# A change to a kernel

A Trainium2 kernel in raw Bass. Each change is traced through the code before it is run; then its result is given, and at the end why.

## The inputs

From the reference program:

~~~python
D_MODEL = 1024
BATCH = 1
SEQ = 512
DEPTH = 1
ROPE_THETA = 500000.0
NORM_EPS = 1e-6
BLOCK_Q = 128
MLA_HEADS = 8
MLA_NOPE_DIM = 64
MLA_ROPE_DIM = 32
MLA_QK_DIM = MLA_NOPE_DIM + MLA_ROPE_DIM
MLA_V_DIM = 64
MLA_Q_RANK = 384
MLA_KV_RANK = 256
MLA_WIDTH = MLA_HEADS * MLA_V_DIM
DIFF_HEADS = 4
DIFF_HEAD_DIM = 64
DIFF_V_DIM = 2 * DIFF_HEAD_DIM
DIFF_ROT_DIM = DIFF_HEAD_DIM // 4
DIFF_QK_WIDTH = DIFF_HEADS * 2 * DIFF_HEAD_DIM
DIFF_WIDTH = DIFF_HEADS * DIFF_V_DIM
N_BRANCHES = 2
IN_SIZES = (MLA_Q_RANK, MLA_KV_RANK, MLA_ROPE_DIM, DIFF_QK_WIDTH, DIFF_QK_WIDTH, DIFF_WIDTH, N_BRANCHES * D_MODEL)
IN_WIDTH = MLA_Q_RANK + MLA_KV_RANK + MLA_ROPE_DIM + 2 * DIFF_QK_WIDTH + DIFF_WIDTH + N_BRANCHES * D_MODEL
FFN_HIDDEN = ((-(-8 * D_MODEL // 3) + 255) // 256) * 256
CHUNK = 64
EPS = 1e-6
ATT_HEADS = 16
ATT_KV_HEADS = 2
HEAD_DIM = 64
ATT_GROUP = ATT_HEADS // ATT_KV_HEADS
ATT_WIDTH = ATT_HEADS * HEAD_DIM
KV_WIDTH = ATT_KV_HEADS * HEAD_DIM
def setup_inputs(seed=0):
    out = dict(first_inputs(seed))
    for name, value in second_inputs(seed + 1).items():
        if name != "x":
            out[name + "_2"] = value
    return out
def setup_inputs(seed=0):
    import zlib
    import numpy as np
    out = dict(_drawn_inputs(seed))
    spreads = {}
    factors = {'norm_mix_g': 3.063,
     'b_gate': 3.195,
     'mla_q_norm_g': 8.0,
     'mla_kv_norm_g': 8.0,
     'diff_lambda_k1': 8.0,
     'diff_lambda_q2': 8.0,
     'diff_subln_g': 6.647,
     'norm_ffn_g': 3.972,
     'norm_final_g': 2.842,
     'norm_g_2': 3.021,
     'b_merge_2': 24.562,
     'att_sinks_2': 64.0,
     'sg_b_2': 2.905,
     'sg_ln_g_2': 8.0,
     'sg_ln_b_2': 29.666}
    for name, (base, spread) in spreads.items():
        noise = np.random.default_rng([zlib.crc32(name.encode()), seed]).standard_normal(out[name].shape)
        drawn = base * np.exp(spread * noise) if base else spread * noise
        out[name] = __import__('jax').numpy.asarray(drawn.astype(out[name].dtype))
    for name, factor in factors.items():
        out[name] = (out[name] * factor).astype(out[name].dtype)
    return out
~~~

## The kernel

This version passes the check below. Parts that the changes do not touch are left out, as marked.

~~~python
import math
from contextlib import ExitStack
import concourse.bass as bass
from concourse import mybir
ALU = mybir.AluOpType
ACT = mybir.ActivationFunctionType
AX = mybir.AxisListType
F32 = mybir.dt.float32
F32R = mybir.dt.float32r
I32 = mybir.dt.int32
P = 128
S = 512
TT = S // P
D = 1024
KD = D // P
UNIT = 2048
EPS = 1e-6
NEG = -1e30
MH, MN, MR, MV = 8, 64, 32, 64
MQ = MN + MR
QR, KVR = 384, 256
LAT = QR + KVR + MR
DH, DD, DV = 4, 64, 128
FF = 2816
KF = FF // P
LAMBDA_INIT = 0.8 - 0.6 * math.exp(0.0)
AH, AG, AD = 16, 2, 64
CHUNK = 64
ROWS = [("norm_mix_g", 8), ("b_gate", 16), ("mla_q_norm_g", 3), ("mla_kv_norm_g", 2), ("diff_subln_g", 1),
# ... lines 30 to 33 left out
NROWS = sum(c for _, c in ROWS)
COUNTS = [("lat", 3), ("dv", 2), ("qn", 2), ("qp", 1), ("kn", 2), ("mv", 1), ("dk", 2), ("dq", 2),
# ... lines 36 to 38 left out
U0 = {}
_u = 0
for _n, _c in COUNTS:
    U0[_n] = _u
    _u += _c
NU = _u
GATE_B = [U0["gate_b"]] + [U0["merge"] + i for i in (0, 2, 4)]
MRG_D = [U0["merge"] + i for i in (1, 3, 5, 6)]
DOWN_K = (4, 4, 4, 4, 4, 2)
WIDE = {"lat": 2, "mv": 1, "dv": 2, "out": 2, "down": 6, "vs": 2, "wo": 2}
GROUP, PLACE, FULL = [], [], {}
# ... lines 50 to 63 left out
def group_of(u):
    return GROUP[u]
def window_head(i, e):
    return 4 * (i // 2) + i % 2 + 2 * e
ACT_FREED = ([group_of(U0[n]) + i for n in ("dk", "dq") for i in range(2)]
             + [group_of(U0[n]) + i for n in ("za", "ga", "gs") for i in range(4)])
LAG = 3
# ... lines 71 to 75 left out
        def step_of(n):
            return next(p for p in range(len(weights)) if self.cuts[p + 1] > n)
# ... lines 78 to 82 left out
            for m in range(2):
                self.banks.setdefault(step_of(n0 + (m + 1) * n // 2 - 1) + 1, []).append((first + i, m))
    def started(self, p):
        return self.starts.get(p, ())
    def pieces(self, p):
        a, b = self.cuts[p], self.cuts[p + 1]
        return [(self.first + i, max(a, n0) - n0, min(b, n0 + n) - n0)
                for i, (n0, n) in enumerate(zip(self.begins, self.per)) if a < b and n0 < b and a < n0 + n]
MLA_STEPS = 4 * MH + LAG
MLA_STREAM = Stream(U0["dk"], [48] * 4, [0, 0, 2] + [(5, 4, 2, 4)[p % 4] for p in range(3, 4 * MH)] + [5] * LAG)
SPLIT_AT = {12 + i: [(0, i)] for i in range(4)}
SPLIT_AT.update({18 + i: [(1, i)] for i in range(4)})
SPLIT_AT.update({25 + i: [(2, i)] for i in range(4)})
SPLIT_AT[MLA_STEPS] = [(3, i) for i in range(4)]
DIFF_STEPS = 4 * DH + LAG + 4
DIFF_STREAM = Stream(U0["gate_m"] + 1, [24, 48, 24, 48, 24, 48, 24, 48],
                     [2] * 4 * DH + [4] * LAG + [5, 5, 5, 0])
WIN_PIECES = 32
WIN_STEPS = WIN_PIECES + LAG + 2
WIN_STREAM = Stream(U0["zs"], [48] * 4, [1] * WIN_STEPS)
def act_freed(g, m):
    return 2 * sum(a < g for a in ACT_FREED) + m + 1
def dve_freed(g, m):
    return 2 * (g - sum(a < g for a in ACT_FREED)) + m + 1
def scaled_when(t, n, by_dve, by_act):
    d, a = 3 * (n - 1), 2 * (n - 1)
    return (((by_dve, d + 1),), ((by_act, a + 1),), ((by_dve, d + 2),), ((by_dve, d + 3), (by_act, a + 2)))[t]
def freed(u, m):
    return dve_freed(group_of(u) + m // 2, m % 2)
def first_full(g):
    return FULL[g, 0][1]
def build(nc, A):
    with ExitStack() as ctx:
        def sem(name):
            return ctx.enter_context(nc.semaphore(name))
        def sems(names):
            return [sem(n) for n in names.split()]
        def keep(name, shape, dt=F32):
            return ctx.enter_context(nc.sbuf_tensor(name, shape, dt))
        def overlay(*tensors):
            with ExitStack() as sub:
                return [sub.enter_context(nc.sbuf_tensor(n, s, d)) for n, s, d in tensors]
# ... lines 125 to 137 left out
        xr_b = keep("xr_b", [P, S])
        rope2 = keep("rope2", [P, 2, S])
        tmp = keep("tmp", [P, 2, S])
        (rope_m, rope_d, pt, dq) = overlay(("rope_m", [P, 2, S], F32), ("rope_d", [P, 2, S], F32), ("pt", [P, 2, S], F32),
                                           ("dq", [P, 2, S], F32))
        (p2, o_sb, o_sq) = overlay(("p2", [P, 2, S], F32), ("o_sb", [P, S], F32), ("o_sq", [P, S], F32))
# ... lines 144 to 147 left out
        (qm, km, vm, dk, dv, om_hi, om_lo, prob, qd) = overlay(
            ("qm", [P, MH, S], F32), ("km", [P, MH, S], F32), ("vm", [P, TT, MH * MV], F32), ("dk", [P, DH, S], F32),
            ("dv", [P, TT, S], F32), ("om_hi", [P, 4, S], F32R), ("om_lo", [P, 4, S], F32R), ("prob", [P, 4, S], F32),
            ("qd", [P, 2 * DH, S], F32R))
        (kd_hi, kd_lo, gates, _, od) = overlay(
            ("kd_hi", [P, 2 * DH, S], F32R), ("kd_lo", [P, 2 * DH, S], F32R), ("gates", [P, 8, S], F32),
            ("pad_od", [P, 16, S], F32), ("od", [P, DH, 2, S], F32R))
        (gates_b,) = overlay(("gates_b", [P, 8, S], F32))
        (_, mg_hi, mg_lo) = overlay(("pad_mg", [P, 24, S], F32), ("mg_hi", [P, KD, S], F32R), ("mg_lo", [P, KD, S], F32R))
# ... lines 157 to 162 left out
        with ExitStack() as b2:
            def b2keep(name, shape, dt=F32):
                return b2.enter_context(nc.sbuf_tensor(name, shape, dt))
            def b2share(*tensors):
                with ExitStack() as sub:
                    return [sub.enter_context(nc.sbuf_tensor(n, s, d)) for n, s, d in tensors]
# ... lines 169 to 177 left out
            at_lo = b2keep("at_lo", [P, KD, S], F32R)
            sgb_b = b2keep("sgb_b", [P, 8, P])
            lng_b = b2keep("lng_b", [P, D])
            lnb_b = b2keep("lnb_b", [P, D])
            wg_t = b2keep("wg_t", [P, 8, P])
        ps_mm = ctx.enter_context(nc.psum_tensor("ps_mm", [P, 4, S], F32))
        ps_s = ctx.enter_context(nc.psum_tensor("ps_s", [P, 2, S], F32))
        ps_t = ctx.enter_context(nc.psum_tensor("ps_t", [P, S], F32))
        ps_o = ctx.enter_context(nc.psum_tensor("ps_o", [P, S], F32))
        def side_bank(k):
            return (ps_s[:, 0, :], ps_s[:, 1, :], ps_t[:, :], ps_o[:, :])[k % 4]
        at = [0]
        def cut(n):
            at[0] += n
            assert at[0] <= 384
            return small[:, at[0] - n:at[0]]
        ssq, var, rstd, newton = cut(16), cut(16), cut(16), cut(16)
        part = cut(32)
        nmax, rsum, rinv = cut(8), cut(8), cut(8)
# ... lines 197 to 209 left out
        first_bank_full, bank_free, bank_free_act = sems("first_bank_full bank_free bank_free_act")
# ... lines 211 to 225 left out
        d_swapped, d_roped, qd_hi_made, qd_lo_made, kd_hi_made, kd_lo_made = sems(
            "d_swapped d_roped qd_hi_made qd_lo_made kd_hi_made kd_lo_made")
# ... lines 228 to 235 left out
        merged, merged_hi, merged_lo, silu_made, h_made, h_hi_made, h_lo_made = sems(
            "merged merged_hi merged_lo silu_made h_made h_hi_made h_lo_made")
# ... lines 238 to 248 left out
        def chunks(ap):
            return ap.rearrange("a (k p) n -> p (a k) n", p=P)
# ... lines 251 to 256 left out
        C_DQ, C_DK, C_DV = LAT, LAT + 512, LAT + 1024
        C_G = LAT + 1536
# ... lines 259 to 268 left out
            def wide(m, c, at, ks=(4, 4)):
                k0 = sum(ks[:at])
                return m[:, k0:k0 + ks[at], c:c + 512], ks[at], 512
# ... lines 272 to 305 left out
        def slot(t, s, k, w):
            return t[:, s, 0:k * w].rearrange("p (k n) -> p k n", k=k)
        block = ctx.enter_context(nc.Block())
        @block.sync
        def _(sp):
            def load(u, s, src, k, w):
                dst = slot(stage, s, k, w)
                if len(src.shape) == 4:
                    dst = dst.rearrange("p k (h e) -> p k h e", h=src.shape[2])
                    for kk in range(k):
                        sp.dma_start(dst[:, kk], src[:, kk]).then_inc(w_landed[s], 16)
                else:
                    sp.dma_start(dst, src).then_inc(w_landed[s], 16)
            def straight(u):
                if u >= 2:
                    sp.wait_ge(w_lo_made, u - 1)
                load(u, u % 2, *unit_source(u))
            xv = A["x"].rearrange("a (t p) d -> p (a t) d", p=P)
            src0, k0, w0 = unit_source(0)
            def first_part(kk):
                sp.dma_start(slot(stage, 0, k0, w0)[:, kk, :], src0[:, kk, :]).then_inc(first_landed[kk], 16)
            for t in range(TT):
                sp.dma_start(x_in[:, t, :], xv[:, t, :]).then_inc(x_landed[t], 16)
                if t == 0:
                    first_part(0)
            first_part(1)
            first_part(2)
            first_part(3)
            sp.dma_start(freq, A["rope_freq"]).then_inc(freq_landed, 16)
            sp.dma_start(pos_i[:, :], A["positions"].broadcast_to([P, S])).then_inc(pos_landed, 16)
            straight(1)
            for i, name in enumerate(("diff_lambda_q1", "diff_lambda_k1", "diff_lambda_q2", "diff_lambda_k2")):
                sp.dma_start(lamv[:, i, :], A[name].broadcast_to([P, DD])).then_inc(lam_landed, 16)
            sp.dma_start(sinkb, A["att_sinks_2"].broadcast_to([P, AH])).then_inc(sink_landed, 16)
            for u in range(2, U0["out"]):
                straight(u)
            sp.wait_ge(od_made, DH)
            sp.wait_ge(diff_pv_done, 4 * DH)
            for t in range(TT):
                sp.dma_start(res[:, t, :], xv[:, t, :]).then_inc(res_landed, 16)
            for u in range(U0["out"], U0["ffn"]):
                straight(u)
            u0 = U0["ffn"]
            with sp.Fori(0, KF // 2) as j:
                for h, wv in enumerate((w_gate, w_up)):
                    lo_due = sp.snap(j * 2 + (u0 + h - 1))
                    c0 = sp.snap(j * 256)
                    sp.wait_ge(w_lo_made, lo_due)
                    s = (u0 + h) % 2
                    sp.dma_start(slot(stage, s, 8, 256), wv[:, :, bass.ds(c0, 256)]).then_inc(w_landed[s], 16)
            sp.dma_start(gf_b[:, :], A["norm_final_g"].rearrange("(a d) -> a d", a=1).broadcast_to([P, D])
                         ).then_inc(gf_landed, 16)
            for u in range(U0["down"], U0["q2"]):
                straight(u)
            for u in range(U0["q2"], NU):
                if u == U0["za"] + 1:
                    sp.dma_start(wg_in[:, :, :], A["sg_w_2"].rearrange("a g i j -> i (a g) j")).then_inc(wg_landed, 16)
                if u == U0["u2"] + 2:
                    sp.wait_ge(win_pv_done, WIN_PIECES)
                    sp.wait_ge(a_turned, 8)
                    sp.dma_start(sgb_b[:, :, :].rearrange("p g i -> p (g i)"),
                                 A["sg_b_2"].rearrange("a g i -> a (g i)").broadcast_to([P, D])
                                 ).then_inc(sgb_landed, 16)
                    sp.dma_start(lng_b[:, :], A["sg_ln_g_2"].broadcast_to([P, D])).then_inc(ln_landed, 16)
                    sp.dma_start(lnb_b[:, :], A["sg_ln_b_2"].broadcast_to([P, D])).then_inc(ln_landed, 16)
                if u == U0["wo"]:
                    sp.wait_ge(vs_normed, TT)
                    sp.dma_start(lng_b[:, :], A["final_g_2"].rearrange("(a d) -> a d", a=1).broadcast_to([P, D])
                                 ).then_inc(fg_landed, 16)
                straight(u)
            ov = A["out"].rearrange("a (t p) d -> p (a t) d", p=P)
            for t in range(TT):
                for done, count in scaled_when(t, 1, fin_made, fin_made_act):
                    sp.wait_ge(done, count)
                sp.dma_start(ov[:, t, :], res[:, t, :]).then_inc(out_written, 16)
            sp.wait_ge(out_written, 16 * TT)
        def landed_count(u):
            def dmas(v):
                return 0 if v == 0 else 3 if U0["qn"] <= v < U0["kn"] else 2 if U0["kn"] <= v < U0["dk"] else 1
            return 16 * sum(dmas(v) for v in range(u % 2, u + 1, 2))
        @block.gpsimd
        def _(pool):
# ... lines 388 to 404 left out
            G = nc.gpsimd
            linked = [4]
            def linked_after(ins):
                linked[0] += 1
                ins.then_inc(pool_chain, 1)
                pool.wait_ge(pool_chain, linked[0])
# ... lines 411 to 439 left out
        def _(act):
            for name, n in ROWS:
                act.dma_start(rows[ROW0[name]:ROW0[name] + n, :], A[name].rearrange("a (r p) -> (a r) p", p=P)
                              ).then_inc(rows_landed if ROW0[name] else first_row_landed, 16)
            def hi(u):
                s = u % 2
                src, k, w = unit_source(u)
                act.wait_ge(w_landed[s], landed_count(u))
                if u >= 2:
                    act.wait_ge(w_used, u - 1)
                nc.scalar.activation(w_hi[:, s, 0:k * w], stage[:, s, 0:k * w], ACT.Copy).then_inc(w_hi_made, 1)
            def bank(u, b):
                g, m = group_of(u) + b // 2, b % 2
                by, count = FULL[g, m]
                if by == "first":
                    act.wait_ge(first_bank_full, count)
                else:
                    act.wait_ge(w_used, count)
                return ps_mm[:, 2 * (g % 2) + m, :]
            def hi_half(u, h):
                s = u % 2
                src, k, w = unit_source(u)
                act.wait_ge(w_landed[s], landed_count(u))
                if u >= 2:
                    act.wait_ge(w_used, u - 1)
                n = k * w // 2
                ins = nc.scalar.activation(w_hi[:, s, h * n:(h + 1) * n], stage[:, s, h * n:(h + 1) * n], ACT.Copy)
                if h:
                    ins.then_inc(w_hi_made, 1)
            def squares(src, out, acc, signal):
                nc.scalar.activation(out, src, ACT.Square, accum_out=acc).then_inc(signal, 1)
            def norm_hi_chunk(row, base, k):
                act.wait_ge(norm_turned, base + k + 1)
                nc.scalar.activation(act_hi[:, k, :], side_bank(k), ACT.Copy,
                                     scale=col[:, ROW0[row] + k:ROW0[row] + k + 1]).then_inc(norm_hi, 1)
            def norm_hi_chunks(row, base):
                for k in range(KD):
                    norm_hi_chunk(row, base, k)
            def gate_bank(u, m, c):
                g = (gates, gates_b)[c // 8][:, c % 8, :]
                act.wait_ge(bank_free, freed(u, m))
                nc.scalar.activation(g, g, ACT.Tanh, scale=0.5,
                                     bias=hcol[:, ROW0["b_gate"] + c:ROW0["b_gate"] + c + 1]).then_inc(gates_made, 1)
            def diff_bank(u, m):
                n = 2 * (u - U0["dk"]) + m
                if n < DH:
                    nc.scalar.activation(dk[:, n, :], bank(u, m), ACT.Copy).then_inc(bank_free_act, 1)
                else:
                    if n >= DH + 2:
                        act.wait_ge(qd_lo_made, 2 * (n - DH - 1))
                    nc.scalar.activation(dq[:, n % 2, :], bank(u, m), ACT.Copy, scale=DD ** -0.5
                                         ).then_inc(bank_free_act, 1)
            def diff_q_hi(hd):
                act.wait_ge(d_roped, DH + hd + 1)
                for e in range(2):
                    rr = slice(e * DD, e * DD + DD)
                    nc.scalar.activation(qd[rr, 2 * hd + e, :], dq[rr, hd % 2, :], ACT.Copy).then_inc(qd_hi_made, 1)
            def diff_k_hi(hd, piece):
                e = piece // 2
                half = (piece % 2) ^ e
                act.wait_ge(d_roped, hd + 1)
                act.wait_ge(s_full, 8 * hd + 8)
                nc.scalar.activation(kd_hi[half * DD:half * DD + DD, 2 * hd + e, :], dk[e * DD:e * DD + DD, hd, :],
                                     ACT.Copy).then_inc(kd_hi_made, 1)
            def scale_tiles(out, src, c0=0, signal=norm_scaled_act):
                for t, n in ((1, D), (3, D // 2)):
                    nc.scalar.activation(out[:, t, 0:n], src[:, t, 0:n], ACT.Copy, scale=rstd[:, c0 + t:c0 + t + 1]
                                         ).then_inc(signal, 1)
            def half_scale(m, made, out, src, signal):
                act.wait_ge(rstd_made, made)
                t, n = ((1, D), (3, D // 2))[m]
                nc.scalar.activation(out[:, t, 0:n], src[:, t, 0:n], ACT.Copy, scale=rstd[:, t:t + 1]
                                     ).then_inc(signal, 1)
            def part_squares(i, t, kind, src, out, signal):
                c = 8 * kind + 4 * i + t
                squares(src[:, t, 512 * i:512 * i + 512], out, part[:, c:c + 1], signal)
# ... lines 516 to 518 left out
            for t in range(TT):
# ... lines 520 to 523 left out
                nc.scalar.activation(act_hi[:, 0, t * P:(t + 1) * P], ps_mm[:, t, 0:P], ACT.Copy,
                                     scale=col[:, 0:1]).then_inc(first_hi if t < TT - 1 else norm_hi, 1)
            for k in range(1, 4):
                cc = slice(512 * k, 512 * k + 512)
# ... lines 528 to 540 left out
            def sincos(n, tab):
                act.wait_ge(angle_ready, n + 1)
                nc.scalar.activation(tab[:, 1, :], tab[:, 0, :], ACT.Sin).then_inc(act_chain, 1)
                act.wait_ge(act_chain, 2 * n + 1)
                nc.scalar.activation(tab[:, 0, :], tab[:, 0, :], ACT.Abs).then_inc(act_chain, 1)
                act.wait_ge(act_chain, 2 * n + 2)
                nc.scalar.activation(tab[:, 0, :], tab[:, 0, :], ACT.Sin, scale=-1.0, bias=halfpi
                                     ).then_inc(sincos_made, 1)
            def latent_squares(n, t, a, b):
                act.wait_ge(norm_squared, TT)
                if n:
                    act.wait_ge(lat_squared, n)
                squares(lat[:, t, a:b], tmp[:, 0, 0:b - a], ssq[:, 4 * (n // 4) + t:4 * (n // 4) + t + 1], lat_squared)
# ... lines 554 to 570 left out
            def spread_q(h):
                if h % 4 == 0:
                    act.wait_ge(qp_roped, h // 4 + 1)
                nc.scalar.activation(qm[MN:MQ, h, :], prob[32 * (h % 4):32 * (h % 4) + 32, 2 + h // 4, :],
                                     ACT.Copy).then_inc(q_spread, 1)
            for u in range(U0["qn"] + 1, U0["dk"] + 1):
                hi(u)
                v = u - 1
                if v < U0["qp"] or U0["kn"] <= v < U0["mv"]:
                    dst, i, scale = (qm, v - U0["qn"], MQ ** -0.5) if v < U0["qp"] else (km, v - U0["kn"], 1.0)
                    for m in range(2):
                        nc.scalar.activation(dst[0:MN, 4 * i + 2 * m + 1, :], bank(v, m)[MN:P, :],
                                             ACT.Copy, scale=scale).then_inc(nope_kept, 1)
                if v == U0["kn"] + 1 or v == U0["mv"]:
                    for h in range(2 * (v - U0["kn"]) - 2, 2 * (v - U0["kn"])):
# ... lines 586 to 588 left out
            NP = 4 * MH
            for p in range(MLA_STEPS + 3):
                if p > LAG and (p - LAG - 1) % 4 == 3 and p - LAG - 1 < NP:
                    h = (p - LAG - 1) // 4
                    rr = slice((h % 2) * MV, (h % 2) * MV + MV)
                    act.wait_ge(pv_done, p - LAG)
                    nc.scalar.activation(om_hi[rr, h // 2, :], ps_o[rr, :], ACT.Copy).then_inc(o_hi_made, 1)
                if LAG <= p < NP + LAG:
                    q = p - LAG
                    n = P * (q % 4 + 1)
                    act.wait_ge(t_full, q + 1)
                    if q >= 2:
                        act.wait_ge(pv_done, q - 1)
                    nc.scalar.activation(pt[:, q % 2, 0:n], ps_t[:, 0:n], ACT.Copy).then_inc(pt_made, 1)
                if p < NP:
                    n = P * (p % 4 + 1)
# ... lines 605 to 607 left out
                    if p >= 4:
                        act.wait_ge(t_full, p - 3)
                    nc.scalar.activation(prob[:, p % 4, 0:n], ps_s[:, p % 2, 0:n], ACT.Exp,
                                         bias=nmax[:, p % 4:p % 4 + 1],
                                         accum_out=rsum[:, p % 4:p % 4 + 1]).then_inc(exp_made, 1)
                if p < 2:
                    spread_q(4 + 2 * p)
                    spread_q(5 + 2 * p)
                for u, m in MLA_STREAM.banks.get(p, ()):
                    diff_bank(u, m)
                for u, m in MLA_STREAM.banks.get(p - 2, ()):
                    if u >= U0["dq"]:
                        diff_q_hi(2 * (u - U0["dq"]) + m)
                for hd, piece in SPLIT_AT.get(p, ()):
                    diff_k_hi(hd, piece)
                for h in range(2):
                    for u in MLA_STREAM.started(p - 1 - h):
                        hi_half(u + 1, h)
                if p == MLA_STEPS + 1:
                    hi(U0["gate_m"] + 1)
            for m in range(2):
                gate_bank(U0["gate_m"], m, m)
            NP = 4 * DH
            for p in range(DIFF_STEPS + 1):
                hd, r = (p - LAG - 4) // 4, (p - LAG - 4) % 4
                if 0 <= hd < DH and r == 0:
                    act.wait_ge(diff_pv_done, 4 * hd + 4)
                    act.wait_ge(diff_rinv_made, hd + 1)
                    if hd:
                        act.wait_ge(o_turned, hd)
                    for t in range(TT):
                        c = 4 * (hd % 2) + t
                        nc.scalar.activation(o_sb[:, t * P:(t + 1) * P], ps_o[:, t * P:(t + 1) * P], ACT.Copy,
                                             scale=diff_rinv[:, c:c + 1]).then_inc(o_copied, 1)
                if 0 <= hd < DH and r == 3:
                    act.wait_ge(o_turned, hd + 1)
# ... lines 644 to 646 left out
                if LAG <= p < NP + LAG:
# ... lines 648 to 650 left out
                    if q >= 2:
                        act.wait_ge(diff_pv_done, q - 1)
                    nc.scalar.activation(pt[:, q % 2, 0:n], ps_t[:, 0:n], ACT.Copy).then_inc(diff_pt_made, 1)
                if p < NP:
                    n = P * (p % 4 + 1)
# ... lines 656 to 670 left out
                    i = u - U0["gate_m"]
                    if u >= U0["gate_b"]:
                        gate_bank(u, m, 8 + m)
                    elif i % 2 == 0:
                        gate_bank(u, m, i + m)
                for u in DIFF_STREAM.started(p):
                    hi(u + 1)
            def merge_hi(c):
                act.wait_ge(merged, c + 1)
                nc.scalar.activation(mg_hi[:, c, :], gates[:, c, :], ACT.Copy, scale=0.5).then_inc(merged_hi, 1)
            for i in range(1, 4):
                hi(GATE_B[i] + 1)
                for m in range(2):
                    gate_bank(GATE_B[i], m, 8 + 2 * i + m)
                hi(MRG_D[i - 1] + 1)
                if i < 3:
                    for m in range(2):
                        merge_hi(2 * i - 2 + m)
            hi(MRG_D[3] + 1)
            for c in range(4, 8):
                merge_hi(c)
            def hi_at(u, s, count, k, w):
                act.wait_ge(w_landed[s], count)
                act.wait_ge(w_used, u - 1)
                nc.scalar.activation(w_hi[:, s, 0:k * w], stage[:, s, 0:k * w], ACT.Copy).then_inc(w_hi_made, 1)
            uf = U0["ffn"]
            gf = group_of(uf)
            lc = {uf % 2: landed_count(uf - 2) + 16, (uf + 1) % 2: landed_count(uf - 1) + 16}
            def ffn_squares(n, t):
                act.wait_ge(bank_free, freed(U0["out"] + 2 * n + 1, t))
                if t >= 2 or n:
                    act.wait_ge(norm_squared, TT + 4 * n + t - 1)
                part_squares(n, t, 0, res, tmp[:, t % 2, :], norm_squared)
# ... lines 704 to 758 left out
            def z_bank(u, m):
                if u > U0["zs"]:
                    act.wait_ge(bank_free, freed(u - 1, m))
                nc.scalar.activation(tmp[:, m, :], bank(u, m), ACT.Tanh, scale=0.5
                                     ).then_inc(z_tanh, 1)
# ... lines 764 to 773 left out
            NP = WIN_PIECES
# ... lines 775 to 830 left out
            def sig_bank(u, m, dst, c, row):
                nc.scalar.activation(dst[:, c, :], bank(u, m), ACT.Sigmoid,
                                     bias=col[:, row:row + 1]).then_inc(bank_free_act, 1)
# ... lines 834 to 868 left out
        def _(dve):
            V = nc.vector
            chain = [0]
            def link(ins):
                chain[0] += 1
                ins.then_inc(dve_chain, 1)
                return chain[0]
            def after(n):
                dve.wait_ge(dve_chain, n)
            def lo(u):
                s = u % 2
                src, k, w = unit_source(u)
                dve.wait_ge(w_hi_made, u + 1)
                V.tensor_tensor(w_lo[:, s, 0:k * w], stage[:, s, 0:k * w], w_hi[:, s, 0:k * w].bitcast(F32),
                                ALU.subtract).then_inc(w_lo_made, 1)
            def lo_half(u, h):
                s = u % 2
                src, k, w = unit_source(u)
                dve.wait_ge(w_hi_made, u + 1)
                n = k * w // 2
                ins = V.tensor_tensor(w_lo[:, s, h * n:(h + 1) * n], stage[:, s, h * n:(h + 1) * n],
                                      w_hi[:, s, h * n:(h + 1) * n].bitcast(F32), ALU.subtract)
                if h:
                    ins.then_inc(w_lo_made, 1)
            def bank(u, b):
                g, m = group_of(u) + b // 2, b % 2
                by, count = FULL[g, m]
                if by == "first":
                    dve.wait_ge(first_bank_full, count)
                else:
                    dve.wait_ge(w_used, count)
                return ps_mm[:, 2 * (g % 2) + m, :]
# ... lines 901 to 913 left out
            def rsqrt(n, scale, made=None, c0=0):
                after(link(V.tensor_scalar(var[:, c0:c0 + n], ssq[:, c0:c0 + n], scale, EPS, ALU.mult, ALU.add)))
                rsqrt_of(n, made, c0)
            def add_parts(kinds=1):
                after(link(V.tensor_reduce(ssq[:, 0:4 * kinds],
                                           part[:, 0:8 * kinds].rearrange("p (c i t) -> p c t i", c=kinds, i=2),
                                           AX.X, ALU.add)))
            def half_norm(m, signal, due, made, out, src, scaled):
                dve.wait_ge(signal, due)
                after(link(V.tensor_reduce(ssq[:, 2 * m:2 * m + 2],
                                           part[:, 0:8].rearrange("p (i t) -> p t i", i=2)[:, 2 * m:2 * m + 2, :],
                                           AX.X, ALU.add)))
                rsqrt(2, 1.0 / D, made, 2 * m)
                for t, n in (((0, 0),), ((2, 0), (3, D // 2)))[m]:
                    V.tensor_scalar(out[:, t, n:D], src[:, t, n:D], rstd[:, t:t + 1], None, ALU.mult
                                    ).then_inc(scaled, 1)
            def norm_lo_chunk(row, base, k):
                dve.wait_ge(norm_hi, base + k + 1)
                V.scalar_tensor_tensor(out=act_lo[:, k, :], in0=side_bank(k),
                                       scalar=col[:, ROW0[row] + k:ROW0[row] + k + 1],
                                       in1=act_hi[:, k, :].bitcast(F32), op0=ALU.mult, op1=ALU.subtract
                                       ).then_inc(norm_lo, 1)
            def norm_lo_chunks(row, base):
                for k in range(KD):
                    norm_lo_chunk(row, base, k)
            def token_rows(ap, w):
                return ap[:, 0:2 * w].rearrange("p (t n) -> p t n", t=2)
# ... lines 941 to 947 left out
            def scale_tiles(out, src, c0=0, signal=norm_scaled):
                for t, n in ((0, 0), (2, 0), (3, D // 2)):
                    V.tensor_scalar(out[:, t, n:D], src[:, t, n:D], rstd[:, c0 + t:c0 + t + 1], None, ALU.mult
                                    ).then_inc(signal, 1)
# ... lines 952 to 997 left out
            def keep_latents(u):
                for t in range(TT):
                    r = rstd[:, 12 + t:13 + t]
                    if u == 1:
                        V.tensor_scalar(lat[:, t, 0:512], bank(u, t), r, None, ALU.mult).then_inc(bank_free, 1)
                    else:
                        ins = V.tensor_scalar(lat[:, t, 512:LAT], token_rows(bank(u, t // 2), LAT - 512)[:, t % 2, :], r, None,
                                              ALU.mult)
                        if t % 2:
                            ins.then_inc(bank_free, 1)
# ... lines 1008 to 1048 left out
            for t in range(TT):
                V.tensor_scalar(dv[:, t, :], bank(U0["dv"] + 1, t), rstd[:, 12 + t:13 + t], None, ALU.mult
                                ).then_inc(bank_free, 1)
            dve.wait_ge(kpe_spread, MH)
            def rope_bank(u, m, dst, tab, swap, scale=1.0, signal=None, count=None):
                src = bank(u, m)
                t = tmp[:, m, :]
# ... lines 1056 to 1062 left out
                if signal is not None:
                    V.tensor_tensor(dst, dst, t, ALU.add).then_inc(signal, 1)
                    dve.wait_ge(signal, count)
                else:
# ... lines 1067 to 1085 left out
                        V.tensor_copy(km[0:MN, 4 * i + 2 * m, :], src[0:MN, :]).then_inc(bank_free, 1)
            for t in range(TT):
                V.tensor_copy(vm[:, t, :], bank(U0["mv"], t)).then_inc(bank_free, 1)
            def diff_q_lo(hd):
                for e in range(2):
                    rr, other = slice(e * DD, e * DD + DD), slice((1 - e) * DD, (1 - e) * DD + DD)
                    dve.wait_ge(qd_hi_made, 2 * hd + e + 1)
                    V.tensor_tensor(qd[other, 2 * hd + e, :], dq[rr, hd % 2, :], qd[rr, 2 * hd + e, :].bitcast(F32),
                                    ALU.subtract).then_inc(qd_lo_made, 1)
            def diff_k_lo(hd, piece):
                e = piece // 2
                half = (piece % 2) ^ e
                rr = slice(e * DD, e * DD + DD)
                dve.wait_ge(kd_hi_made, 4 * hd + 2 * e + 1)
                V.tensor_tensor(kd_lo[half * DD:half * DD + DD, 2 * hd + e, :], dk[rr, hd, :],
                                kd_hi[rr, 2 * hd + e, :].bitcast(F32), ALU.subtract).then_inc(kd_lo_made, 1)
            NP = 4 * MH
            for p in range(MLA_STEPS + 3):
                if p < NP:
# ... lines 1105 to 1120 left out
                    b = q % 4
                    dve.wait_ge(exp_made, q + 1)
                    after(link(V.reciprocal(rinv[:, b:b + 1], rsum[:, b:b + 1])))
                    V.tensor_scalar(prob[:, b, 0:n], prob[:, b, 0:n], rinv[:, b:b + 1], None, ALU.mult
                                    ).then_inc(p_ready, 1)
                if p < 2:
                    lo_half(U0["dk"], p)
                for u, m in MLA_STREAM.banks.get(p, ()):
                    n = 2 * (u - U0["dk"]) + m
                    dve.wait_ge(bank_free_act, act_freed(group_of(u), m))
                    if n >= 2:
                        dve.wait_ge(d_roped, n - 1)
                    V.stream_shuffle(tmp[:, n % 2, :], dk[:, n, :] if n < DH else dq[:, n % 2, :], swap8
                                     ).then_inc(d_swapped, 1)
                for u, m in MLA_STREAM.banks.get(p - 2, ()):
                    if u >= U0["dq"]:
                        diff_q_lo(2 * (u - U0["dq"]) + m)
                for hd, piece in SPLIT_AT.get(p, ()):
                    diff_k_lo(hd, piece)
                for h in range(2):
                    for u in MLA_STREAM.started(p - 3 - h):
                        lo_half(u + 1, h)
                if p == MLA_STEPS + 1:
                    lo(U0["gate_m"] + 1)
            def gate_norm(u, m, c):
                V.tensor_tensor((gates, gates_b)[c // 8][:, c % 8, :], bank(u, m), xr_b[:, :], ALU.mult
                                ).then_inc(bank_free, 1)
            def gated(u, m, c):
                dve.wait_ge(gates_made, c + 1)
                g = (gates, gates_b)[c // 8][:, c % 8, :]
                V.scalar_tensor_tensor(out=g, in0=g, scalar=1.0, in1=bank(u, m),
                                       op0=ALU.add, op1=ALU.mult).then_inc(bank_free, 1)
            for m in range(2):
                gate_norm(U0["gate_m"], m, m)
            dve.wait_ge(lam_exp, 1)
            after(link(V.tensor_tensor(neglam, lexp[:, 1:2], lexp[:, 0:1], ALU.subtract)))
            link(V.tensor_scalar(neglam, neglam, LAMBDA_INIT, None, ALU.subtract))
            NP = 4 * DH
            for p in range(DIFF_STEPS + 1):
                hd, r = (p - LAG - 4) // 4, (p - LAG - 4) % 4
                if 0 <= hd < DH and r == 3:
                    dve.wait_ge(od_hi_made, hd + 1)
                    V.scalar_tensor_tensor(out=od[:, hd, 1, :], in0=ps_t[:, :],
# ... lines 1164 to 1175 left out
                if 1 <= p <= NP:
# ... lines 1177 to 1183 left out
                    V.scalar_tensor_tensor(out=prob[:, b, 0:n], in0=p2[:, q % 2, 0:n],
                                           scalar=mix[:, b:b + 1], in1=prob[:, b, 0:n], op0=ALU.mult,
                                           op1=ALU.add).then_inc(diff_p_ready, 1)
                    if b == 3:
                        c = 4 * (q // 4 % 2)
# ... lines 1189 to 1199 left out
                        gated(u, m, i - 1 + m)
                    else:
                        gate_norm(u, m, i + m)
                for u in DIFF_STREAM.started(p - 1):
                    lo(u + 1)
            def merge(c):
                u, m = MRG_D[c // 2], c % 2
                gated(u, m, 8 + c)
                dve.wait_ge(bank_free, freed(u, m))
                V.tensor_tensor(gates[:, c, :], gates[:, c, :], gates_b[:, c, :], ALU.add).then_inc(merged, 1)
            def merge_lo(c):
                dve.wait_ge(merged_hi, c + 1)
                V.scalar_tensor_tensor(out=mg_lo[:, c, :], in0=gates[:, c, :], scalar=0.5,
                                       in1=mg_hi[:, c, :].bitcast(F32), op0=ALU.mult, op1=ALU.subtract
                                       ).then_inc(merged_lo, 1)
            for i in range(1, 4):
                lo(GATE_B[i] + 1)
                for m in range(2):
                    gate_norm(GATE_B[i], m, 8 + 2 * i + m)
                lo(MRG_D[i - 1] + 1)
                for m in range(2):
                    merge(2 * i - 2 + m)
# ... lines 1222 to 1231 left out
            def add_residual(t, ps, n0):
                r = res[:, t, n0:n0 + 512]
                return V.tensor_tensor(r, ps, r, ALU.add)
            def lo_at(u, s, k, w):
                dve.wait_ge(w_hi_made, u + 1)
                V.tensor_tensor(w_lo[:, s, 0:k * w], stage[:, s, 0:k * w], w_hi[:, s, 0:k * w].bitcast(F32),
                                ALU.subtract).then_inc(w_lo_made, 1)
# ... lines 1239 to 1241 left out
            for i in range(4):
# ... lines 1243 to 1250 left out
                for t in range(TT if i % 2 else 0):
                    add_residual(t, bank(u, t), 512 * (i // 2)).then_inc(bank_free, 1)
            for k in range(4, KD):
                norm_lo_chunk("norm_ffn_g", KD, k)
# ... lines 1255 to 1311 left out
            def q_rests(n):
                for e in range(2):
                    rr, other = slice(e * AD, e * AD + AD), slice((1 - e) * AD, (1 - e) * AD + AD)
                    dve.wait_ge(q2_hi_made, 2 * n + e + 1)
                    V.tensor_tensor(q_split[other, 2 * n + e, :], prob2[rr, n % 2, :],
                                    q_split[rr, 2 * n + e, :].bitcast(F32), ALU.subtract).then_inc(q2_lo_made, 1)
# ... lines 1318 to 1333 left out
            def z_bank(u, m, c, n):
                dve.wait_ge(z_tanh, n + 1)
                V.scalar_tensor_tensor(out=gu[:, c, :], in0=tmp[:, m, :], scalar=1.0, in1=bank(u, m), op0=ALU.add,
                                       op1=ALU.mult).then_inc(bank_free, 1)
# ... lines 1338 to 1359 left out
            NP = WIN_PIECES
# ... lines 1361 to 1432 left out
            def layer_norm(t):
                c0 = link(V.tensor_scalar(vs[:, t, :], vs[:, t, :], mean[:, t:t + 1], rstd[:, t:t + 1], ALU.subtract,
                                          ALU.mult))
                after(c0)
                after(link(V.tensor_tensor(vs[:, t, :], vs[:, t, :], lng_b[:, :], ALU.mult)))
                V.tensor_tensor(vs[:, t, :], vs[:, t, :], lnb_b[:, :], ALU.add).then_inc(vs_normed, 1)
# ... lines 1439 to 1494 left out
        def _(pe):
            T = nc.tensor
            PASSES = ((0, 0), (0, 1), (1, 0))
            def bank_due(g, m):
                if g >= 2:
                    if g - 2 in ACT_FREED:
                        pe.wait_ge(bank_free_act, act_freed(g - 2, m))
                    else:
                        pe.wait_ge(bank_free, dve_freed(g - 2, m))
# ... lines 1504 to 1573 left out
            def straight(u, kind, acts, a=0, b=None, chunk_waits=None, w_by_chunk=False):
                src, k, w = unit_source(u)
                g = group_of(u)
                unit(u, u % 2, g % 2, lambda m: bank_due(g, m), kind, k, w, acts, a, b,
                     chunk_waits=chunk_waits, w_by_chunk=w_by_chunk)
            def stream(st, p, acts):
                for u, a, b in st.pieces(p):
                    straight(u, "F", acts(u), a, b)
            def keep_warm(n):
                for _ in range(n):
                    T.matmul(ps_o[:, :], ident_r[:, :], window_r[:, :, :].rearrange("p e n -> p (e n)"),
                             start=True, stop=True)
# ... lines 1586 to 1603 left out
            def turn_x(t, k):
                out = side_bank(k)[:, t * P:(t + 1) * P] if k else ps_mm[:, t, 0:P]
                return T.transpose(out, x_in[:, t, k * P:(k + 1) * P], ident[:, :])
            def first_products(t, kk):
                for n, (wp, ap) in enumerate(PASSES):
                    ins = T.matmul(ps_mm[:, t, :], acts_x[ap][:, kk, t * P:(t + 1) * P],
                                   slot((w_hi, w_lo)[wp], 0, 4, 512)[:, kk, :], start=(kk == 0 and n == 0), stop=False)
                return ins
# ... lines 1612 to 1661 left out
            pe.wait_ge(bank_free, freed(U0["mv"] - 1, 1))
            pe.wait_ge(kpe_spread, MH)
            NP = 4 * MH
            for p in range(MLA_STEPS):
# ... lines 1666 to 1689 left out
                        pe.wait_ge(bank_free, freed(U0["mv"], 3))
                    pe.wait_ge(pt_made, q + 1)
                    if t == 0 and h:
                        pe.wait_ge(o_free, h)
                    hh = slice((h // 2) * 2 * MV, (h // 2 + 1) * 2 * MV)
                    for j in range(t + 1):
                        ins = T.matmul(ps_o[:, t * P:(t + 1) * P], vm[:, j, hh],
                                       pt[:, q % 2, j * P:(j + 1) * P], start=(j == 0), stop=(j == t))
                    ins.then_inc(pv_done, 1)
            straight(U0["gate_m"], "F", acts_x)
            pe.wait_ge(bank_free, freed(U0["dv"] + 1, 3))
            pe.wait_ge(o_free, MH)
            om = (om_hi, om_lo)
            NP = 4 * DH
            for p in range(DIFF_STEPS):
                if p < NP:
                    h, t = p // 4, p % 4
                    n = P * (t + 1)
                    for e in range(2):
                        if p >= 1:
                            pe.wait_ge(diff_exp_made, 2 * (p - 1) + e + 1)
                        if t == 0 and e == 0:
                            pe.wait_ge(qd_lo_made, 2 * h + 2)
                            pe.wait_ge(kd_lo_made, 4 * h + 4)
                        for k in (kd_hi, kd_lo):
# ... lines 1715 to 1746 left out
            for i in range(1, 4):
                straight(GATE_B[i], "F", acts_x)
                if i == 1:
                    pe.wait_ge(od_made, DH)
                straight(MRG_D[i - 1], "F", (od[:, :, 0, :], od[:, :, 1, :]))
            straight(MRG_D[3], "F", (od[:, :, 0, :], od[:, :, 1, :]))
            def turn_token(u, t, ks):
                pe.wait_ge(bank_free, freed(u, t))
                for k in ks:
                    if t == 0 and k >= 4:
                        pe.wait_ge(norm_lo, KD + k - 3)
                    ins = T.transpose(side_bank(k)[:, t * P:(t + 1) * P], res[:, t, k * P:(k + 1) * P], ident[:, :])
                    if t == TT - 1:
                        ins.then_inc(norm_turned, 1)
            def turn_first(t):
                if t == 1:
                    for tt in range(TT):
                        turn_token(U0["out"] + 1, tt, range(4))
            def turn_last(t):
                if t:
                    turn_token(U0["out"] + 3, t - 1, range(4, KD))
# ... lines 1768 to 1773 left out
            def turn_rest(kk):
                if kk == 2:
                    turn_token(U0["out"] + 3, 3, range(4, KD))
# ... lines 1777 to 1785 left out
                    def due(m):
                        pe.wait_ge(bank_free, j * 4 + (freed(uf + h, m) - 4))
# ... lines 1788 to 1813 left out
            NP = WIN_PIECES
# ... lines 1815 to 1893 left out
_INS = ["x", "positions", "norm_mix_g", "w_in", "b_gate", "mla_q_norm_g", "mla_w_uq", "mla_kv_norm_g", "mla_w_ukv",
# ... lines 1895 to 1912 left out
def kernel(**inputs):
# ... lines 1914 to 1918 left out
    for name in _INS:
        a = np.ascontiguousarray(inputs[name])
        arrays[f"in_{name}"] = a
        aps[name] = nc.dram_tensor(f"in_{name}", a.shape, mybir.dt.from_np(a.dtype), kind="ExternalInput").ap()
    arrays["rope_freq"] = rope_frequencies()
    aps["rope_freq"] = nc.dram_tensor("rope_freq", (P, 2), F32, kind="ExternalInput").ap()
    aps["out"] = nc.dram_tensor("out", (1, S, D), F32, kind="ExternalOutput").ap()
# ... lines 1926 to 1929 left out
~~~

## The check

Each version is built for the chip and then run in the instruction-level simulator with its race detector on. The run must end, and the outputs must be finite and agree with the reference within bounds. A version can fail by a data race, a semaphore race, a deadlock, NaN or inf, wrong values, a read of memory that it has not written, or a refusal by the build. The simulator fills memory that was never written with NaN and refuses most reads of bytes that still belong to an earlier tile.

## Change 1, to the kernel above

~~~diff
--- before.py
+++ after.py
@@ -89,7 +89,7 @@
         return [(self.first + i, max(a, n0) - n0, min(b, n0 + n) - n0)
                 for i, (n0, n) in enumerate(zip(self.begins, self.per)) if a < b and n0 < b and a < n0 + n]
 MLA_STEPS = 4 * MH + LAG
-MLA_STREAM = Stream(U0["dk"], [48] * 4, [0, 0, 2] + [(5, 4, 2, 4)[p % 4] for p in range(3, 4 * MH)] + [5] * LAG)
+MLA_STREAM = Stream(U0["dk"], [48] * 5, [0, 0, 2] + [4] * (4 * MH - 3) + [5] * LAG + [6])
 SPLIT_AT = {12 + i: [(0, i)] for i in range(4)}
 SPLIT_AT.update({18 + i: [(1, i)] for i in range(4)})
 SPLIT_AT.update({25 + i: [(2, i)] for i in range(4)})
@@ -184,6 +184,8 @@
         ps_s = ctx.enter_context(nc.psum_tensor("ps_s", [P, 2, S], F32))
         ps_t = ctx.enter_context(nc.psum_tensor("ps_t", [P, S], F32))
         ps_o = ctx.enter_context(nc.psum_tensor("ps_o", [P, S], F32))
+        def gate_tile(c):
+            return dq[:, c, :] if c < 2 else (gates, gates_b)[c // 8][:, c % 8, :]
         def side_bank(k):
             return (ps_s[:, 0, :], ps_s[:, 1, :], ps_t[:, :], ps_o[:, :])[k % 4]
         at = [0]
@@ -341,6 +343,7 @@
                 straight(u)
             sp.wait_ge(od_made, DH)
             sp.wait_ge(diff_pv_done, 4 * DH)
+            sp.wait_ge(merged_lo, 2)
             for t in range(TT):
                 sp.dma_start(res[:, t, :], xv[:, t, :]).then_inc(res_landed, 16)
             for u in range(U0["out"], U0["ffn"]):
@@ -476,7 +479,7 @@
                 for k in range(KD):
                     norm_hi_chunk(row, base, k)
             def gate_bank(u, m, c):
-                g = (gates, gates_b)[c // 8][:, c % 8, :]
+                g = gate_tile(c)
                 act.wait_ge(bank_free, freed(u, m))
                 nc.scalar.activation(g, g, ACT.Tanh, scale=0.5,
                                      bias=hcol[:, ROW0["b_gate"] + c:ROW0["b_gate"] + c + 1]).then_inc(gates_made, 1)
@@ -614,19 +617,18 @@
                     spread_q(4 + 2 * p)
                     spread_q(5 + 2 * p)
                 for u, m in MLA_STREAM.banks.get(p, ()):
-                    diff_bank(u, m)
+                    if u == U0["gate_m"]:
+                        gate_bank(u, m, m)
+                    else:
+                        diff_bank(u, m)
                 for u, m in MLA_STREAM.banks.get(p - 2, ()):
-                    if u >= U0["dq"]:
+                    if U0["dq"] <= u < U0["gate_m"]:
                         diff_q_hi(2 * (u - U0["dq"]) + m)
                 for hd, piece in SPLIT_AT.get(p, ()):
                     diff_k_hi(hd, piece)
                 for h in range(2):
                     for u in MLA_STREAM.started(p - 1 - h):
                         hi_half(u + 1, h)
-                if p == MLA_STEPS + 1:
-                    hi(U0["gate_m"] + 1)
-            for m in range(2):
-                gate_bank(U0["gate_m"], m, m)
             NP = 4 * DH
             for p in range(DIFF_STEPS + 1):
                 hd, r = (p - LAG - 4) // 4, (p - LAG - 4) % 4
@@ -677,7 +679,7 @@
                     hi(u + 1)
             def merge_hi(c):
                 act.wait_ge(merged, c + 1)
-                nc.scalar.activation(mg_hi[:, c, :], gates[:, c, :], ACT.Copy, scale=0.5).then_inc(merged_hi, 1)
+                nc.scalar.activation(mg_hi[:, c, :], gate_tile(c), ACT.Copy, scale=0.5).then_inc(merged_hi, 1)
             for i in range(1, 4):
                 hi(GATE_B[i] + 1)
                 for m in range(2):
@@ -1092,6 +1094,9 @@
                     dve.wait_ge(qd_hi_made, 2 * hd + e + 1)
                     V.tensor_tensor(qd[other, 2 * hd + e, :], dq[rr, hd % 2, :], qd[rr, 2 * hd + e, :].bitcast(F32),
                                     ALU.subtract).then_inc(qd_lo_made, 1)
+            def gate_norm(u, m, c):
+                V.tensor_tensor(gate_tile(c), bank(u, m), xr_b[:, :], ALU.mult
+                                ).then_inc(bank_free, 1)
             def diff_k_lo(hd, piece):
                 e = piece // 2
                 half = (piece % 2) ^ e
@@ -1127,31 +1132,28 @@
                     lo_half(U0["dk"], p)
                 for u, m in MLA_STREAM.banks.get(p, ()):
                     n = 2 * (u - U0["dk"]) + m
+                    if u == U0["gate_m"]:
+                        dve.wait_ge(qd_lo_made, 2 * DH)
+                        gate_norm(u, m, m)
+                        continue
                     dve.wait_ge(bank_free_act, act_freed(group_of(u), m))
                     if n >= 2:
                         dve.wait_ge(d_roped, n - 1)
                     V.stream_shuffle(tmp[:, n % 2, :], dk[:, n, :] if n < DH else dq[:, n % 2, :], swap8
                                      ).then_inc(d_swapped, 1)
                 for u, m in MLA_STREAM.banks.get(p - 2, ()):
-                    if u >= U0["dq"]:
+                    if U0["dq"] <= u < U0["gate_m"]:
                         diff_q_lo(2 * (u - U0["dq"]) + m)
                 for hd, piece in SPLIT_AT.get(p, ()):
                     diff_k_lo(hd, piece)
                 for h in range(2):
                     for u in MLA_STREAM.started(p - 3 - h):
                         lo_half(u + 1, h)
-                if p == MLA_STEPS + 1:
-                    lo(U0["gate_m"] + 1)
-            def gate_norm(u, m, c):
-                V.tensor_tensor((gates, gates_b)[c // 8][:, c % 8, :], bank(u, m), xr_b[:, :], ALU.mult
-                                ).then_inc(bank_free, 1)
             def gated(u, m, c):
                 dve.wait_ge(gates_made, c + 1)
-                g = (gates, gates_b)[c // 8][:, c % 8, :]
+                g = gate_tile(c)
                 V.scalar_tensor_tensor(out=g, in0=g, scalar=1.0, in1=bank(u, m),
                                        op0=ALU.add, op1=ALU.mult).then_inc(bank_free, 1)
-            for m in range(2):
-                gate_norm(U0["gate_m"], m, m)
             dve.wait_ge(lam_exp, 1)
             after(link(V.tensor_tensor(neglam, lexp[:, 1:2], lexp[:, 0:1], ALU.subtract)))
             link(V.tensor_scalar(neglam, neglam, LAMBDA_INIT, None, ALU.subtract))
@@ -1206,10 +1208,10 @@
                 u, m = MRG_D[c // 2], c % 2
                 gated(u, m, 8 + c)
                 dve.wait_ge(bank_free, freed(u, m))
-                V.tensor_tensor(gates[:, c, :], gates[:, c, :], gates_b[:, c, :], ALU.add).then_inc(merged, 1)
+                V.tensor_tensor(gate_tile(c), gate_tile(c), gate_tile(8 + c), ALU.add).then_inc(merged, 1)
             def merge_lo(c):
                 dve.wait_ge(merged_hi, c + 1)
-                V.scalar_tensor_tensor(out=mg_lo[:, c, :], in0=gates[:, c, :], scalar=0.5,
+                V.scalar_tensor_tensor(out=mg_lo[:, c, :], in0=gate_tile(c), scalar=0.5,
                                        in1=mg_hi[:, c, :].bitcast(F32), op0=ALU.mult, op1=ALU.subtract
                                        ).then_inc(merged_lo, 1)
             for i in range(1, 4):
@@ -1696,7 +1698,7 @@
                         ins = T.matmul(ps_o[:, t * P:(t + 1) * P], vm[:, j, hh],
                                        pt[:, q % 2, j * P:(j + 1) * P], start=(j == 0), stop=(j == t))
                     ins.then_inc(pv_done, 1)
-            straight(U0["gate_m"], "F", acts_x)
+            stream(MLA_STREAM, MLA_STEPS, lambda u: acts_x)
             pe.wait_ge(bank_free, freed(U0["dv"] + 1, 3))
             pe.wait_ge(o_free, MH)
             om = (om_hi, om_lo)
~~~

### Trace

1. Hunks in order.
- `MLA_STREAM`: five units of 48 pieces instead of four, over 36 weights instead of 35. The fifth unit is `gate_m`.
- `gate_tile(c)`: `dq[:, c, :]` for c < 2, else the former `gates`/`gates_b` slice.
- sync: `sp.wait_ge(merged_lo, 2)` before the `res` loads.
- scalar: `gate_bank` uses `gate_tile`. The `gate_m` banks are taken in the MLA loop, `diff_q_hi` is bounded above, and `hi(gate_m+1)` and the trailing `gate_bank` loop go. `merge_hi` reads `gate_tile`.
- vector: `gate_norm` moves up and is called in the loop after a wait on `qd_lo_made`. `lo(gate_m+1)` and the trailing `gate_norm` loop go. `gated`, `merge` and `merge_lo` use `gate_tile`.
- tensor: the `straight(gate_m)` after the loop becomes `stream(MLA_STREAM, MLA_STEPS, ...)`.

2. Which steps does the stream produce? The body that forms `cuts` is left out. The old weights sum to 126 for 192 pieces, so proportional scaling is the natural reading. The new weights sum to 2 + 116 + 15 + 6 = 139 for 240 pieces. After p the cut is about 240*cum/139: p=2 gives 3, p=5 gives 24, p=9 gives 51, p=30 gives 196, p=33 gives 221, p=34 gives 229 and p=35 gives 240. The end pieces 23, 47, 71, 95, 119, 143, 167, 191, 215 and 239 give bank steps 6, 10, 13, 17, 20, 24, 27, 31, 34 and 36. Both engine loops run p = 0..37, so every entry is visited. The tensor loop ends at 34 and the call after it issues step 35, so no piece is dropped.

3. Is unit dk+4 really `gate_m`? The old stream's last unit made `hi_half(u + 1)` serve the unit that `straight(U0["gate_m"])` then consumed with no other conversion. The numbering is contiguous.

4. Are weight conversions counted once each? dq+1 begins at piece 144, step 23. The scalar engine converts `gate_m` at 24 and 25, and the vector engine at 26 and 27; products start at step 30. `gate_m` starting at 30 triggers `hi_half(gate_m+1)` at 31 and 32 and `lo_half` at 33 and 34. That replaces exactly the removed `hi` and `lo` at 36, so `w_hi_made` and `w_lo_made` keep their totals. The slot of `gate_m+1` is that of dq+1; `act.wait_ge(w_used, u - 1)` requires dq+1 consumed, which step 30 does (196 > 191). Closed.

5. PSUM reuse: `bank_due(g, m)` for `gate_m` looks at g-2, dq's first group, which is in `ACT_FREED`. The scalar engine frees it in `diff_bank` at 20 and 24, well before 30. The vector engine reads `gate_m`'s bank 0 only once `FULL` says so, while the tensor engine writes the other bank, so no collision arises. `unit`'s signalling is left out, but the same "F" path serves the dk and dq pieces.

6. Does `gate_norm` overwrite live `dq`? Head 6 in the combined count uses `dq[:, 0]`, head 7 uses `dq[:, 1]`. The last `diff_q_lo` runs at 31 + 2 = 33, ahead of 34. Its wait `qd_hi_made` covers the scalar reads, and `dve.wait_ge(qd_lo_made, 2 * DH)` asks for 8 = two per head over four heads. This explicit completion wait covers same-engine reads too. The rotation writers precede through `d_roped`, waited on in `diff_q_hi`. Closed by that wait.

7. Do earlier diff steps upset the head pipeline? `diff_bank` for n=6 at step 27 waits `qd_lo_made` 2, produced by vector step 22. For n=7 at 31 it waits 4, produced at 26. `diff_q_hi` runs at 22, 26, 29 and 33 after swaps at 20, 24, 27 and 31. Key splits for heads 0..3 at 12, 18, 25 and 35 come after banks 6, 10, 13 and 17. Each is also guarded by `d_roped` and `s_full`.

8. Deadlock at 34 and 36? Scalar step 34 waits `bank_free` from vector step 34, which needs tensor step 33's pieces. Those need scalar and vector work no later than 33, such as `pt_made` 30 from scalar step 32. Scalar step 36 waits for the stream call after the tensor loop. Tensor step 34 needs `pt_made` 32, made by scalar step 34 before its bank wait. The final stream stands before `pe.wait_ge(o_free, MH)`, so it does not need later output splitting. The vector loop's partly omitted output work shows no wait that contradicts this.

9. Does removing the trailing pair remove an ordering? Formerly `gate_norm` implied that every PV product had ended. Bank 1 now fills only after the tensor loop, and both engines take it at step 36, before the diff loop. So reuse of `pt`, `prob` and `p2` keeps that edge. Bank 0 is taken earlier, but its destination is no longer over `vm`: `overlay` puts `gates[0:4]` over `vm`, and only c ≥ 2 still go there. Those come with `gate_m+2`, after all PV work.

10. Does anything overwrite gate tiles 0 and 1 through the diff phase? In the overlay, dq is the fourth pair. `p2` covers `rope_m`, `o_sb` and `o_sq` cover `rope_d`, and `pt` is separate. Eight rows of S equal the size of `res` [P, 4, 1024], whose declaration is left out; the added wait is consistent with `res` covering dq. `merged_lo` ≥ 2 means `merge_lo(0)` and `merge_lo(1)` finished, and each waited for `merged_hi`; hence all readers are done before the DMA writes.

11. Can that wait block itself? After it the sync queue loads `out`. `merge(1)` needs units through merge+1, and `merge_hi(0)` and `merge_hi(1)` are in the scalar i=1 trip, before `hi(U0["out"])`. All those units are loaded before the wait. The calls to `merge_lo` sit in omitted lines 1222 to 1231. If they all followed `lo(MRG_D[3] + 1)`, the queue would deadlock, but nothing printed shows that, and the scalar side's placement speaks for the early order.

12. Are users of tiles 0 and 1 consistent? `gate_norm`, `gate_bank`, `gated`, `merge`, `merge_hi` and `merge_lo` all go through `gate_tile`. c=8+ resolves to `gates_b[:, c % 8]` as before. The gate tiles are F32 in SBUF, plus one PSUM input in `gate_norm` and `gated`, which is legal. `bank_free` increments keep their order: mv's four, then `gate_m`'s two.

13. Weighing: no printed line shows a fault. The riskiest new access is the `gate_norm` write into `dq` during MLA, closed by the wait for `qd_lo_made` 8; next is the `res` load, closed by `merged_lo` 2. The remaining risk is the omitted placement of `merge_lo`. The forecast is a pass.

Verdict before the run: it passes the check (chance of passing: 83 in 100).

### Result

The version passed the check. It also gave the right result on a Trainium2 chip.

## Why change 1 passed

A near version failed with a data race:

~~~text
RaceCondition: Single-core race (core 0)
READ(rope_m) without proper synchronization with prior op WRITE(p2) which is Activation instruction #197, but this READ is only synchronized with Activation instructions through #195.
Prior Instruction I-982 : ACT Activation wait:S[diff_p_ready]>=1 out=[dt.float32@p2_set:[[1024, 128], [1, 384]], dt.float32@small_set+263:[[384, 128], [1, 1]]] in=[dt.float32@ps_s_set+512:[[1024, 128], [1, 384]], dt.float32@small_set+101:[[384, 128], [1, 1]], 1, 0] func=ActivationFunctionType.Exp  update:S[diff_exp_made]++1
[cut]
~~~

From that version to this one:

~~~diff
--- before.py
+++ after.py
@@ -186,5 +186,5 @@
         ps_o = ctx.enter_context(nc.psum_tensor("ps_o", [P, S], F32))
         def gate_tile(c):
-            return rope_m[:, c, :] if c < 2 else (gates, gates_b)[c // 8][:, c % 8, :]
+            return dq[:, c, :] if c < 2 else (gates, gates_b)[c // 8][:, c % 8, :]
         def side_bank(k):
             return (ps_s[:, 0, :], ps_s[:, 1, :], ps_t[:, :], ps_o[:, :])[k % 4]
@@ -1134,4 +1134,5 @@
                     n = 2 * (u - U0["dk"]) + m
                     if u == U0["gate_m"]:
+                        dve.wait_ge(qd_lo_made, 2 * DH)
                         gate_norm(u, m, m)
                         continue
~~~

The most fragile point is where gate tiles 0 and 1 live between the MLA loop and the merge. The code decides it. The overlay `(p2, o_sb, o_sq)` lies over `rope_m` and `rope_d`, while `return dq[:, c, :] if c < 2` puts the tiles in the fourth tensor, which the printed differential-phase writes do not touch.

The near version used `rope_m[:, c, :]`. Its message names `WRITE(p2)`, an Exp over 384 columns from `ps_s_set+512` into the first row of `p2`, and an unordered `READ(rope_m)`. The reader is not named. It is likely `gated` for c = 0, `in0=g`, on the vector engine. Ordering alone would not save that tile, because the Exp overwrites it.

Choosing `dq` adds one duty: the last query heads must be split first. `dve.wait_ge(qd_lo_made, 2 * DH)` waits for all 8 increments. Each `diff_q_lo` has itself waited for its `qd_hi_made`, so the scalar reads are covered as well. A version with `dq` but without this wait was not run.

At the far end, `sp.wait_ge(merged_lo, 2)` holds the `res` loads until both tiles have been read. That `res` covers `dq` is likely; its declaration is left out.

The trace in hindsight. The forecast was right. Step 10 decided it: "`p2` covers `rope_m`" is what the near version's message confirms, and the printed overlays put `dq` outside `p2`, `o_sb` and `o_sq`; step 6 closed the write into `dq`.

Step 11 is false in one place: "`merge(1)` needs units through merge+1". Before it the vector queue runs `lo(MRG_D[i - 1] + 1)`, so merge+2 must have landed too; it is loaded before the new wait, so the conclusion stands.

Recounting gives the same 126, 139, cuts and bank steps. Steps 2 and 4 rest on the unprinted `cuts` and `starts`, step 5 on `unit`, step 8 on omitted tensor and vector lines, step 10 on the declaration of `res`, step 11 on the placement of `merge_lo`. The pass settles the `merge_lo` deadlock doubt.

To carry over. When a value is computed earlier and parked in an overlaid buffer, list every tensor sharing those bytes until its last read. Then find the completion wait covering the buffer's old readers and the one holding back its next writer.
